# A change to a kernel

A Trainium2 kernel in raw Bass. Each change is traced through the code before it is run; then its result is given, and at the end why.

## The inputs

From the reference program:

~~~python
D_MODEL = 1024
BATCH = 1
SEQ = 1024
DEPTH = 2
N_MIXERS = 2
EXPAND = 2
D_INNER = EXPAND * D_MODEL
HEAD_SIZE = 64
N_HEADS = D_INNER // HEAD_SIZE
LORA_DECAY = 64
LORA_A = 64
LORA_V = 32
N_LERP = 6
CONV_WIDTH = 3
N_RWKV = (DEPTH + 1) // 2
N_CONV = DEPTH // 2
RMS_EPS = 1e-6
GN_EPS = 64e-5
L2_EPS = 1e-12
DEPTH_2 = 1
D_MIX = D_MODEL
ATT_HEADS = 8
ATT_HEAD_DIM = 64
ATT_WIDTH = ATT_HEADS * ATT_HEAD_DIM
KV_LATENT = 128
IDX_HEADS = 8
IDX_DIM = 32
TOPK_MAX = 256
Q_BLOCK = 128
SSM_WIDTH = D_MIX - ATT_WIDTH
GROUP_CH = 16
N_GROUPS = SSM_WIDTH // GROUP_CH
STATE = 64
DT_MIN = 0.001
DT_MAX = 0.1
LN_EPS = 1e-5
DEEPNORM_ALPHA = (2 * DEPTH_2) ** 0.25
DEEPNORM_BETA = (8 * DEPTH_2) ** -0.25
SPLITS = (ATT_WIDTH, KV_LATENT, IDX_HEADS * IDX_DIM, IDX_DIM, IDX_HEADS, ATT_WIDTH, SSM_WIDTH, SSM_WIDTH)
D_IN = sum(SPLITS)
_drawn_inputs = setup_inputs
def setup_inputs(seed=0):
    out = dict(first_inputs(seed))
    for name, value in second_inputs(seed + 1).items():
        if name != "x":
            out[name + "_2"] = value
    return out
def setup_inputs(seed=0):
    import zlib
    import numpy as np
    out = dict(_drawn_inputs(seed))
    spreads = {}
    factors = {'a_w1': 4.399,
     'a_w2': 4.371,
     'a_lnw': 4.951,
     'a_lnb': 4.961,
     'b_norm': 2.926,
     'final_norm': 2.872,
     'kv_norm_g_2': 8.0,
     'w_uk_2': 3.329,
     'w_uv_2': 2.762,
     'log_dt_2': 64.0,
     'a_re_2': 64.0,
     'a_im_2': 64.0,
     'b_re_2': 64.0,
     'b_im_2': 64.0,
     'c_re_2': 64.0,
     'c_im_2': 64.0,
     'b_glu_2': 64.0,
     'ln_b_2': 5.699}
    for name, (base, spread) in spreads.items():
        noise = np.random.default_rng([zlib.crc32(name.encode()), seed]).standard_normal(out[name].shape)
        drawn = base * np.exp(spread * noise) if base else spread * noise
        out[name] = __import__('jax').numpy.asarray(drawn.astype(out[name].dtype))
    for name, factor in factors.items():
        out[name] = (out[name] * factor).astype(out[name].dtype)
    return out
~~~

## The kernel

This version passes the check below. Parts that the changes do not touch are left out, as marked.

~~~python
import math
from contextlib import ExitStack
import concourse.bass as bass
from concourse import mybir
F32 = mybir.dt.float32
F32R = mybir.dt.float32r
ACT = mybir.ActivationFunctionType
ALU = mybir.AluOpType
P = 128
SEQ = 1024
D = 1024
DI = 2048
ND = D // P
NF = DI // P
HEAD = 64
HALF = 512
NHALF = SEQ // HALF
CH = 64
NCH = 4
PASS = NCH * CH
NPASS = HALF // PASS
CONV = 3
LORA = 64
RMS_EPS = 1e-6
GN_EPS = 64e-5
L2_EPS = 1e-12
DECAY = math.exp(-0.5)
class Semaphores(dict):
    def __init__(self, nc, prefix):
        self.nc, self.prefix = nc, prefix
    def __missing__(self, name):
        self[name] = self.nc.alloc_semaphore(self.prefix + name)
        return self[name]
    def give_back(self):
        self.nc.clear_and_free_semaphores(list(self.values()))
        self.nc.all_engine_barrier()
def build_constants(nc, sb, block, s, scratch, base):
    k = dict(base)
    per_head = ("diag", "center", "upper_incl", "upper", "neg16u", "neg16l", "neg32l", "neg64l")
    k.update((n, sb("const_" + n, [P, CH], F32)) for n in per_head)
    k["minus_half"] = sb("const_minus_half", [P, 1], F32)
    k.update((n, scratch[i]) for i, n in enumerate(("b16", "b32", "b64", "work")))
    k["chunk_keep"] = sb("const_chunk_keep", [P, PASS], F32)
    @block.gpsimd
    def _(pool):
        count = [0]
        def step(ins):
            count[0] += 1
            ins.then_inc(s["const_step"], 1)
            pool.wait_ge(s["const_step"], count[0])
        def select(t, compare, base, pattern, mult, fill, blocks=None):
            v = t[:, :] if blocks is None else t[:, :].rearrange("p (a b) -> p a b", b=blocks)
            step(nc.gpsimd.affine_select(out=v, in_=v, compare_op=compare, fill=fill, base=base,
                                         pattern=pattern, channel_multiplier=mult))
        step(nc.gpsimd.memset(k["ident"][:, :], 0.0))
        select(k["ident"], ALU.not_equal, 0, [[-1, P]], 1, 1.0)
        step(nc.gpsimd.memset(k["ones"][:, :], 1.0))
        for name, n in (("b16", 16), ("b32", 32), ("b64", 64)):
            t = k[name]
            step(nc.gpsimd.memset(t[:, :], 1.0))
            select(t, ALU.is_ge, 0, [[-n, P // n], [0, n]], 1, 0.0, n)
            select(t, ALU.is_ge, n - 1, [[n, P // n], [0, n]], -1, 0.0, n)
        def by_head(name, src):
            for hd in range(2):
                r = slice(hd * HEAD, (hd + 1) * HEAD)
                step(nc.gpsimd.tensor_copy(k[name][r, :], src[r, r]))
        by_head("diag", k["ident"])
        work = k["work"]
        step(nc.gpsimd.tensor_scalar(work[:, :], k["b64"][:, :], -1.0 / HEAD, 0.0, ALU.mult, ALU.add))
        step(nc.gpsimd.tensor_tensor(work[:, :], k["ident"][:, :], work[:, :], ALU.add))
        by_head("center", work)
        for name, base in (("upper_incl", 0), ("upper", -1)):
            step(nc.gpsimd.memset(work[:, :], 1.0))
            select(work, ALU.is_ge, base, [[1, P]], -1, 0.0)
            by_head(name, work)
        step(nc.gpsimd.tensor_scalar(work[:, :], k["b16"][:, :], -1.0, 0.0, ALU.mult, ALU.add))
        select(work, ALU.is_ge, -1, [[1, P]], -1, 0.0)
        by_head("neg16u", work)
        step(nc.gpsimd.tensor_scalar(work[:, :], k["b16"][:, :], -1.0, 0.0, ALU.mult, ALU.add))
        select(work, ALU.is_ge, -1, [[-1, P]], 1, 0.0)
        by_head("neg16l", work)
        step(nc.gpsimd.tensor_tensor(work[:, :], k["b16"][:, :], k["b32"][:, :], ALU.subtract))
        select(work, ALU.is_ge, -1, [[-1, P]], 1, 0.0)
        by_head("neg32l", work)
        step(nc.gpsimd.tensor_tensor(work[:, :], k["b32"][:, :], k["b64"][:, :], ALU.subtract))
        select(work, ALU.is_ge, -1, [[-1, P]], 1, 0.0)
        by_head("neg64l", work)
        step(nc.gpsimd.memset(k["minus_half"][:, :], -0.5))
        step(nc.gpsimd.memset(k["chunk_keep"][:, :], 1.0))
        nc.gpsimd.memset(k["chunk_keep"][:, 0:PASS:CH], 0.0).then_inc(s["const"], 1)
    return k
def rwkv_block(nc, d, yd, base):
    with ExitStack() as ctx:
        def sb(name, shape, dt=F32):
            return ctx.enter_context(nc.sbuf_tensor("a_" + name, shape, dt))
        s = Semaphores(nc, "a_")
        bank = [ctx.enter_context(nc.psum_tensor(f"a_bank{i}", [P, HALF], F32)) for i in range(8)]
        VEC = ("a_w0", "a_a0", "a_kk", "a_ka", "a_rk", "a_lnw", "a_lnb")
        W0, A0, KK, KA, RK, LNW, LNB, HW0, HA0, OMKA = range(10)
        NVEC = 10
        pcols = sb("pcols", [P, NVEC, NF])
        dcols = sb("dcols", [P, 7, ND])
        hT = sb("hT", [P, ND, PASS + 1])
# ... lines 104 to 110 stand in the diff
        taken = [0]
        def part(*shape):
            n = math.prod(shape)
            flat = scr[:, taken[0]:taken[0] + n]
            taken[0] += n
            if len(shape) == 1:
                return flat
            names = "abc"[:len(shape)]
            return flat.rearrange("p (" + " ".join(names) + ") -> p " + " ".join(names), **dict(zip(names, shape)))
        t = {n: part(PASS) for n in ("sg", "Ls", "eN", "eLp", "as", "ksq", "kk", "k2", "y", "ysq", "yn")}
        pair = [{n: part(PASS) for n in ("eL", "v", "bon", "gs")} for i in range(2)]
        for i in range(2):
            pair[i].update((n, part(NCH, CH)) for n in "BK")
            pair[i]["AR"] = part(NCH, 2, CH)
            pair[i]["pc"] = sb(f"p{i}_pc", [P, NVEC])
        trs = part(4, NCH, CH)
        tr = {n: trs[:, i, :, :] for i, n in enumerate("ABVK")}
        xtok = sb("xtok", [P, PASS // P, D])
        xx = [sb(f"xx{i}", [P, PASS]) for i in range(2)]
        ybuf = [sb(f"ybuf{i}", [P, PASS]) for i in range(2)]
        col2 = {n: sb("c2_" + n, [P, PASS // P]) for n in ("sum", "var", "rstd")}
        sc = {n: sb("sc_" + n, [P, NCH, CH]) for n in ("Arb", "Aak", "Ark", "M32", "M64")}
        iv1, iv2, pr12 = (sb(n, [P, 2, NCH, CH]) for n in ("iv_1", "iv_2", "pr_12"))
        iv = {"S1": iv1[:, 0, :, :], "E1": iv1[:, 1, :, :], "S2": iv2[:, 0, :, :], "E2": iv2[:, 1, :, :], "X": sb("iv_X", [P, NCH, CH])}
        iv["Z"], iv["Y"] = iv["S1"], iv["E1"]
        pr = {n: sb("pr_" + n, [P, NCH, CH]) for n in ("W0", "G", "H")}
        pr["P1"], pr["P2"] = pr12[:, 0, :, :], pr12[:, 1, :, :]
        col4 = {n: sb("c4_" + n, [P, NCH]) for n in ("sum", "var", "rstd")}
        dg = sb("dg", [P, NCH, CH])
        ln = sb("ln", [P, 2])
        S4 = sb("S4", [P, NCH + 1, CH])
        S_all = sb("S_all", [P, NF, CH])
        lwa1 = sb("lwa1", [P, ND, 2 * LORA])
        lwa1m = sb("lwa1m", [P, ND, 2 * LORA])
        ends = sb("ends", [P, 2, HALF])
        rows1 = ends[:, 0, 0:P]
        rows2 = ends[:, 0, P:2 * P]
        junk = ends[:, 0:2, :].rearrange("p a b -> p (a b)")
        x_tok = d["x"][0].rearrange("(h b q) n -> h q b n", h=SEQ // PASS, q=P)
        w_in = d["a_w_in"][0].rearrange("j (k q) n -> j q k n", q=P)
        with nc.Block() as block:
            k = build_constants(nc, sb, block, s, [ends[:, 1, i * P:(i + 1) * P] for i in range(4)], base)
            @block.sync
            def _(sp):
                for i, n in enumerate(VEC):
                    src = d[n][0] if n != "a_rk" else d[n][0].rearrange("h n -> (h n)")
                    sp.dma_start(rows1[i * NF:(i + 1) * NF, :], src.rearrange("(r c) -> r c", c=P)).then_inc(s["rows"], 16)
                sp.dma_start(rows2[0:ND, :], d["a_norm"][0].rearrange("(r c) -> r c", c=P)).then_inc(s["rows"], 16)
                sp.dma_start(rows2[ND:7 * ND, :], d["a_mu"][0].rearrange("j (r c) -> (j r) c", c=P)).then_inc(s["rows"], 16)
                sp.dma_start(lwa1[:, :, w_rows], d["a_w1"][0].rearrange("(k q) n -> q k n", q=P)).then_inc(s["lora1"], 16)
                sp.dma_start(lwa1[:, :, a_rows], d["a_a1"][0].rearrange("(k q) n -> q k n", q=P)).then_inc(s["lora1"], 16)
            @block.tensor
            def _(pe):
                pe.wait_ge(s["rows"], 16 * (len(VEC) + 2))
                pe.wait_ge(s["const"], 1)
                nv, nd = len(VEC) * NF, 7 * ND
                nc.tensor.transpose(bank[0][:, 0:nv], rows1[0:nv, :], k["ident"][0:nv, 0:nv]).then_inc(s["pg"], 1)
                nc.tensor.transpose(bank[1][:, 0:nd], rows2[0:nd, :], k["ident"][0:nd, 0:nd]).then_inc(s["cols"], 1)
            @block.vector
            def _(v):
                first = [("bd", 1), ("gs", 1), ("Yout", 1), ("tail", 2), ("Sc", 1), ("py", 1), ("prs", 1), ("var", 1)]
                first = [(s[name], count) for name, count in first]
                for i, (sem, count) in enumerate(first):
                    nc.vector.memset(iv["X"][:, 0, i:i + 1], 0.0).then_inc(sem, count)
# ... lines 175 to 181 stand in the diff
                nc.vector.memset(S4[:, 3, :], 0.0)
                nc.vector.memset(S4[:, 4, :], 0.0).then_inc(s["bdR"], 1)
                v.wait_ge(s["cols"], 1)
                nc.vector.tensor_copy(dcols[:, :, :].rearrange("p a b -> p (a b)"), bank[1][:, 0:7 * ND])
                nc.vector.tensor_copy(pcols[:, 0:7, :].rearrange("p a b -> p (a b)"), bank[0][:, 0:7 * NF]).then_inc(s["pcols"], 1)
                v.wait_ge(s["pcols"], 1)
                v.wait_ge(s["lora1"], 32)
                for cols, j in ((w_rows, 1), (a_rows, 4)):
                    nc.vector.tensor_tensor(lwa1m[:, :, cols], lwa1[:, :, cols], dcols[:, 1 + j, :].unsqueeze(2).to_broadcast([P, ND, LORA]), ALU.mult).then_inc(s["lora1m"], 1)
                v.wait_ge(s["lora1m"], 2)
                nc.vector.tensor_tensor(lwa1[:, :, :], lwa1[:, :, :], lwa1m[:, :, :], ALU.subtract)
                nc.vector.tensor_scalar(pcols[:, HW0, :], pcols[:, W0, :], 0.5, None, ALU.mult)
                nc.vector.tensor_scalar(pcols[:, HA0, :], pcols[:, A0, :], 0.5, None, ALU.mult)
                nc.vector.tensor_scalar(pcols[:, OMKA, :], pcols[:, KA, :], -1.0, 1.0, ALU.mult, ALU.add).then_inc(s["pcols"], 1)
            @block.scalar
            def _(act):
                act.wait_ge(s["const"], 1)
                nc.scalar.activation(t["y"][:, 0:1], k["ident"][:, 0:1], ACT.Copy).then_inc(s["bonus_out"], 1)
        BLOCKS = [(slice(g * 32, (g + 1) * 32), slice(g % 2 * 32, g % 2 * 32 + 32)) for g in range(4)]
        HEADS = [slice(i * HEAD, (i + 1) * HEAD) for i in range(2)]
        NPS = SEQ // PASS
        STEPS = NPS * NF
        def steps(first, step):
            first(0)
            for n in range(STEPS):
                step(n, n % 2, n % NF, n + 1 if n + 1 < STEPS else None, n - 1 if n else None)
        def prepared(n):
            ps, p = n // NF + 1, n % NF
            return (ps, p) if ps < NPS else (None, None)
        with nc.Block() as block:
            @block.sync
            def _(sp):
                def store(n):
                    sp.wait_ge(s["tail"], n + 3)
                    sp.dma_start(yd[n % NF * P:(n % NF + 1) * P, n // NF * PASS:(n // NF + 1) * PASS], ybuf[n % 2][:, :]).then_inc(s[f"yst{n % 2}"], 16)
                def load_x(ps):
                    if ps:
                        sp.wait_ge(s["xT"], ps * ND // 2)
                    sp.dma_start(xtok[:, :, :], x_tok[ps]).then_inc(s["xtok"], 16)
                load_x(0)
# ... lines 222 to 230 stand in the diff
                        store(m - 3)
                    if m % NF == 3 and m // NF + 1 < NPS:
                        load_x(m // NF + 1)
                    sp.wait_ge(s["pg"], m + 1)
                    sp.dma_start(wt[:, 3, :, :], w_in[3][:, :, cols]).then_inc(s["wg"], 16)
                    sp.wait_ge(s["pv"], m + 1)
                    sp.dma_start(wt[:, 2, :, :], w_in[2][:, :, cols]).then_inc(s["wv"], 16)
                for n in range(STEPS - 3, STEPS):
                    store(n)
                for i in range(2):
                    sp.wait_ge(s[f"yst{i}"], 16 * (STEPS // 2))
            @block.tensor
            def _(pe):
                mm, ident = nc.tensor.matmul, k["ident"]
                def turn_x(ps, i, bk):
                    pe.wait_ge(s["xsc"], ps + 1)
                    for c in (2 * i, 2 * i + 1):
                        for b in range(PASS // P):
                            o = c % 2 * PASS + b * P
                            r = nc.tensor.transpose(bank[bk][:, o:o + P], xtok[:, b, c * P:(c + 1) * P], ident[:, :])
                    r.then_inc(s["xT"], 1)
                def low_in(ps, lo, hi, bk=0):
                    for c in range(lo, hi):
                        pe.wait_ge(s["hTe"], ps * ND + c + 1)
                        mm(bank[bk][:, 0:PASS], lwa1[:, c, :], hT[:, c, 1:PASS + 1], start=(c == 0), stop=False)
                        r = mm(bank[bk][:, 0:PASS], lwa1m[:, c, :], hT[:, c, 0:PASS], start=False, stop=(c == ND - 1))
                    if hi == ND:
                        r.then_inc(s["lwa"], 1)
                def by_head(o, lhs, src):
                    for rows in HEADS:
                        r = mm(o[rows, :], lhs[rows, 0:HEAD], src[rows, :], start=True, stop=True)
                    return r
                turned = [ND // 2]
                def low_rank(m):
                    pe.wait_ge(s["wk"], (m + 1) * 48)
# ... lines 266 to 273 stand in the diff
                    return r
                def keys(m, lo, hi):
                    pe.wait_ge(s["lerps"], m // NF * ND + hi if m == 0 else (m // NF + 1) * ND)
                    r = project(bank[1][:, 0:PASS], 1, lerp[m // NF % 2]["k"], lo, hi)
                    if hi == ND:
                        r.then_inc(s["pk"], 1)
                def receptance(m, lo, hi):
                    if lo == 0:
                        pe.wait_ge(s["wr"], (m + 1) * 16)
                        pe.wait_ge(s["ta"], m + 1)
                    r = project(bank[0][:, 0:PASS], 0, lerp[m // NF % 2]["r"], lo, hi)
                    if hi == ND:
                        r.then_inc(s["prk"], 1)
                def gate(m, lo, hi):
                    if lo == 0:
                        pe.wait_ge(s["wg"], (m + 1) * 16)
                        pe.wait_ge(s["gs"], m + 1)
                    r = project(bank[2][:, 0:PASS], 3, lerp[m // NF % 2]["g"], lo, hi)
                    if hi == ND:
                        r.then_inc(s["pg"], 1)
                def vals(m, lo, hi):
                    if lo == 0:
                        pe.wait_ge(s["wv"], (m + 1) * 16)
                        pe.wait_ge(s["k2"], m + 1)
                    r = project(bank[1][:, 0:PASS], 2, lerp[m // NF % 2]["v"], lo, hi)
                    if hi == ND:
                        r.then_inc(s["pv"], 1)
                def key_norm(m):
                    there = m + 1
                    pe.wait_ge(s["ksq"], there)
                    by_head(bank[6][:, 0:PASS], base["ones"], t["ksq"]).then_inc(s["pss"], 1)
                def bonus_sum(m, e):
                    there = m + 1
# ... lines 307 to 313 stand in the diff
                        for rows in HEADS:
                            r = mm(bank[6][rows, c * CH:(c + 1) * CH], t["y"][rows, c * CH:(c + 1) * CH], dg[rows, c, :], start=True, stop=True)
                    r.then_inc(s["prs"], 1)
                def scores(e, c):
                    for rows in HEADS:
                        r = mm(bank[3][rows, c * 2 * CH:(c + 1) * 2 * CH], e["B"][rows, c, :], e["AR"][rows, c, :, :].rearrange("p w t -> p (w t)"), start=True, stop=True)
                    for rows in HEADS:
                        o = mm(bank[4][rows, c * CH:(c + 1) * CH], e["AR"][rows, c, 0, :], e["B"][rows, c, :], start=True, stop=True)
                    if c == NCH - 1:
                        r.then_inc(s["N"], 1)
                        o.then_inc(s["Mm"], 1)
                def first(m):
                    e = pair[m % 2]
                    for i in range(ND // 2):
                        turn_x(0, i, 2 + i)
                    pe.wait_ge(s["wk"], 48)
                    low_in(0, 0, ND, 6)
                    for c in range(ND):
                        keys(m, c, c + 1)
                    low_rank(m)
                    pe.wait_ge(s["lerps"], ND)
                    gate(m, 0, ND)
                    receptance(m, 0, ND)
                    vals(m, 0, ND)
                    key_norm(m)
                    bonus_sum(m, e)
                    pe.wait_ge(s["bd"], m + 2)
                    for c in range(NCH):
                        scores(e, c)
                def step(n, par, p, m, before):
                    bdt, e2 = pair[par], pair[1 - par]
                    ready = n + 1
                    def quad(bk, lhs, rhs, wide=CH, at=0):
                        for c in range(NCH):
                            for rows in HEADS:
                                r = mm(bank[bk][rows, at + c * wide:at + (c + 1) * wide], lhs[rows, c, :], rhs[rows, c, :], start=True, stop=True)
                        return r
                    def turn(bk, src, at=0, by=k["diag"]):
                        for c in range(NCH):
                            for rows in HEADS:
                                r = mm(bank[bk][rows, at + c * CH:at + (c + 1) * CH], src[rows, c, :], by[rows, :], start=True, stop=True)
                        return r
                    def blocks(bk, lhs, rhs, at=0):
                        for c in range(NCH):
                            for rows, cols in BLOCKS:
                                r = mm(bank[bk][rows, at + c * CH:at + (c + 1) * CH][:, cols], lhs[rows, c, cols], rhs[rows, c, cols], start=True, stop=True)
                        return r
                    def turn_blocks(bk, src, at=0):
                        for c in range(NCH):
                            for rows, cols in BLOCKS:
                                r = mm(bank[bk][rows, at + c * CH:at + (c + 1) * CH][:, cols], src[rows, c, cols], ident[rows, rows], start=True, stop=True)
                        return r
                    def corner(bk, lhs, rhs, inner):
                        for c in range(NCH):
                            for hd in range(2):
                                up, low = (slice(hd * HEAD + i * 32, hd * HEAD + (i + 1) * 32) for i in range(2))
                                src, left = (low, slice(0, 32)) if inner else (up, slice(0, 32))
                                r = mm(bank[bk][up, c * CH + 32:(c + 1) * CH], lhs[src, c, left], rhs[src, c, 32:CH], start=True, stop=True)
                        return r
                    def turn_upper(bk, src):
                        for c in range(NCH):
                            for hd in range(2):
                                up = slice(hd * HEAD, hd * HEAD + 32)
                                r = mm(bank[bk][up, c * CH:c * CH + 32], src[up, c, 0:32], ident[up, up], start=True, stop=True)
                        return r
                    def fill(what, lo, hi):
                        if m is not None:
                            what(m, lo, hi)
                    A, R = bdt["AR"][:, :, 0, :], bdt["AR"][:, :, 1, :]
                    V = bdt["v"][:, :].rearrange("p (c n) -> p c n", n=CH)
                    AR = bdt["AR"][:, :, :, :].rearrange("p c w t -> p c (w t)")
                    two = n + 2
                    pe.wait_ge(s["bonus_out"], two)
                    quad(5, bdt["K"], AR, 2 * CH).then_inc(s["Aak"], 1)
                    chained = n * NCH + 1
                    pe.wait_ge(s["Sc"], chained)
                    pe.wait_ge(s["vcp"], ready)
                    turn(7, A)
                    turn(7, bdt["B"], PASS).then_inc(s["trAB"], 1)
                    prep, at = prepared(n)
# ... lines 394 to 447 left out
                    if prep and 9 <= at <= 12:
                        pe.wait_ge(s["bdR"], m + 2)
                        turn_x(prep, at - 9, 0)
                        turned[0] += 1
                    if prep and at == 14:
                        pe.wait_ge(s["bdR"], m + 2)
                        low_in(prep, 0, 3)
                    pe.wait_ge(s["TT"], ready)
                    pe.wait_ge(s["X_zero"], ready)
                    pe.wait_ge(s["W0c"], ready)
                    quad(4, iv["X"], tr["A"])
                    quad(4, iv["X"], pr["W0"], at=PASS).then_inc(s["pP12"], 1)
                    fill(vals, 2, 5)
                    if prep and at == 14:
                        low_in(prep, 3, 6)
                    def heads(bk, at, c, lhs, rhs, start, stop):
                        for rows in HEADS:
                            r = mm(bank[bk][rows, at + c * CH:at + (c + 1) * CH], lhs[rows, c, :], rhs[rows, c, :], start=start, stop=stop)
                        return r
                    pe.wait_ge(s["P12"], ready)
                    quad(3, pr["P1"], tr["B"]).then_inc(s["pG"], 1)
                    if m is not None:
                        unit = m + 2
                        pe.wait_ge(s["bd"], unit)
                        pe.wait_ge(s["bonus_out"], unit)
                    for c in range(NCH):
                        heads(6, 0, c, tr["K"], tr["V"], True, False)
                        h = heads(6, 0, c, tr["B"], pr["P2"], False, True)
                    h.then_inc(s["pH"], 1)
                    if m is None:
                        pe.wait_ge(s["Ark_out"], ready)
                    quad(5, pr["P1"], sc["Arb"]).then_inc(s["pR"], 1)
                    fill(vals, 5, ND)
                    if prep and at == 14:
                        low_in(prep, 6, ND)
                    if m is not None:
                        gated = m + 2
                        pe.wait_ge(s["gs"], gated)
                    pe.wait_ge(s["G"], ready)
                    for c in range(NCH):
                        if c:
                            states = n * NCH + c + 1
                            pe.wait_ge(s["Sc"], states)
                        heads(7, 0, c, pr["G"], S4, True, True).then_inc(s["pS"], 1)
                        heads(2, 0, c, sc["Ark"], tr["V"], True, False)
                        heads(2, 0, c, sc["Arb"], pr["P2"], False, False)
                        if c == 0:
                            pe.wait_ge(s["R"], ready)
                        o = heads(2, 0, c, R, S4, False, True)
                        if c == NCH - 1:
                            o.then_inc(s["py"], 1)
                        if m is not None:
                            scores(e2, c)
                    if m is None:
                        normed(n)
                steps(first, step)
            @block.scalar
            def _(act):
                a = nc.scalar.activation
                def squares(ps):
                    act.wait_ge(s["xtok"], 16 * ps + 16)
                    for b in range(PASS // P):
                        n = ps * (PASS // P) + b
                        if n:
                            act.wait_ge(s["x2"], n)
                        a(junk, xtok[:, b, :], ACT.Square, accum_out=col2["sum"][:, b:b + 1]).then_inc(s["x2"], 1)
                def turned_x(ps, i, bk):
                    act.wait_ge(s["xT"], ps * (ND // 2) + i + 1)
                    act.wait_ge(s["hcol"], ps + 1)
                    for c in (2 * i, 2 * i + 1):
                        o = c % 2 * PASS
                        a(hT[:, c, 1:PASS + 1], bank[bk][:, o:o + PASS], ACT.Copy, scale=dcols[:, 0, c:c + 1]).then_inc(s["hTe"], 1)
                def low_out(ps, bk=0):
                    act.wait_ge(s["lwa"], ps + 1)
                    if ps:
                        act.wait_ge(s["pwa"], ps * NF)
                    a(hwa[a_rows, :], bank[bk][a_rows, 0:PASS], ACT.Copy)
                    a(hwa[w_rows, :], bank[bk][w_rows, 0:PASS], ACT.Tanh).then_inc(s["hwa"], 1)
                def rates(m, e):
                    act.wait_ge(s["pwa"], m + 1)
# ... lines 528 to 534 stand in the diff
                    a(e["eL"][:, :], t["Ls"][:, :], ACT.Exp, scale=-DECAY)
                    a(t["eN"][:, :], t["Ls"][:, :], ACT.Exp, scale=DECAY).then_inc(s["eLN"], 1)
                def keys(m, e):
                    act.wait_ge(s["pk"], m + 1)
                    a(t["ksq"][:, :], bank[1][:, 0:PASS], ACT.Square, scale=e["pc"][:, KK:KK + 1]).then_inc(s["ksq"], 1)
                    a(t["kk"][:, :], bank[1][:, 0:PASS], ACT.Copy, scale=e["pc"][:, KK:KK + 1]).then_inc(s["kr"], 1)
                def vals(m, e):
                    act.wait_ge(s["pv"], m + 2)
                    act.wait_ge(s["bv"], m + 1)
                    a(e["v"][:, :], bank[1][:, 0:PASS], ACT.Copy).then_inc(s["vcp"], 1)
                def bonus(m, e):
                    act.wait_ge(s["pbon"], m + 1)
                    a(e["bon"][:, :], bank[5][:, 0:PASS], ACT.Copy).then_inc(s["bonus_out"], 1)
                def gate(m, e):
                    act.wait_ge(s["pg"], m + 2)
                    act.wait_ge(s["tail"], m + 1)
                    a(e["gs"][:, :], bank[2][:, 0:PASS], ACT.Tanh, scale=0.5).then_inc(s["tg"], 1)
                def first(m):
                    e = pair[m % 2]
                    squares(0)
                    for i in range(ND // 2):
                        turned_x(0, i, 2 + i)
                    low_out(0, 6)
                    rates(m, e)
                    decays(m, e)
                    keys(m, e)
                    gate(m, e)
                    vals(m, e)
                    bonus(m, e)
                def step(n, par, p, m, before):
                    e = pair[1 - par]
                    def copy(tile, bk, done, scale=1.0):
                        return a(tile[:, :, :].rearrange("p a b -> p (a b)"), bank[bk][:, 0:PASS], ACT.Copy, scale=scale).then_inc(s[done], 1)
                    def four(bk):
                        return bank[bk][:, 0:PASS].rearrange("p (c n) -> p c n", n=CH)
                    def copy_two(tiles, bk, done, scale=1.0):
                        return a(tiles[:, :, :, :].rearrange("p w a b -> p (w a b)"), bank[bk][:, :], ACT.Copy, scale=scale).then_inc(s[done], 1)
                    ready = n + 1
                    act.wait_ge(s["trAB"], ready)
                    copy_two(trs[:, 0:2, :, :], 7, "trAB_out")
                    if m is not None:
                        rates(m, e)
                    act.wait_ge(s["pE2"], ready)
                    copy_two(iv2, 2, "S2E2")
                    act.wait_ge(s["pE4"], ready)
                    act.wait_ge(s["X1"], ready)
                    copy_two(iv1, 7, "S4E4")
                    if m is not None:
                        decays(m, e)
                    act.wait_ge(s["pE8"], ready)
                    copy(iv["E2"], 2, "E8")
                    if m is not None:
                        keys(m, e)
                    act.wait_ge(s["pZY"], 2 * n + 1)
                    copy_two(iv1, 4, "ZY")
                    act.wait_ge(s["trVK"], ready)
                    copy_two(trs[:, 2:4, :, :], 7, "trVK_out")
                    act.wait_ge(s["pZ"], ready)
                    a(iv["Z"][:, :, CH // 2:], four(4)[:, :, CH // 2:], ACT.Copy).then_inc(s["Zc"], 1)
                    act.wait_ge(s["pZY"], 2 * n + 2)
                    a(iv["Y"][:, :, 0:CH // 2], four(3)[:, :, 0:CH // 2], ACT.Copy).then_inc(s["ZY"], 1)
                    act.wait_ge(s["pW0"], ready)
                    copy(pr["W0"], 7, "W0c")
                    if m is not None:
                        bonus(m, e)
                        gate(m, e)
                    act.wait_ge(s["pP12"], ready)
                    copy_two(pr12, 4, "P12", scale=-1.0)
                    prep, at = prepared(n)
                    if prep and 9 <= at <= 12:
                        turned_x(prep, at - 9, 0)
                    if prep and at == 8:
                        squares(prep)
                    if m is not None:
                        vals(m, e)
                    if prep and at == 14:
                        low_out(prep)
                    act.wait_ge(s["py"], n + 2)
                    act.wait_ge(s["prs"], n + 1)
                    act.wait_ge(s["var"], n + 1)
                    for c in range(NCH):
                        cols = slice(c * CH, (c + 1) * CH)
                        o = a(t["ysq"][:, cols], bank[2][:, cols], ACT.Square, accum_out=col4["sum"][:, c:c + 1])
# ... lines 618 to 659 left out
            def _(v):
# ... lines 661 to 681 left out
                def columns(m, e, p):
                    ts(e["pc"][:, :], pcols[:, :, p], 1.0, None, ALU.mult).then_inc(s["pc"], 1)
                def rates(m, e):
# ... lines 685 to 688 left out
                    v.wait_ge(s["ta"], m + 1)
# ... lines 690 to 693 left out
                    v.wait_ge(s["pc"], m + 1)
                    ts(t["k2"][:, :], t["as"][:, :], e["pc"][:, KA:KA + 1], e["pc"][:, OMKA:OMKA + 1], ALU.mult, ALU.add).then_inc(s["kf"], 1)
# ... lines 696 to 710 left out
                def bonus_keys(m, e):
                    v.wait_ge(s["prk"], m + 2)
                    stt(e["bon"][:, :], bank[0][:, 0:PASS], e["pc"][:, RK:RK + 1], t["k2"][:, :], ALU.mult, ALU.mult).then_inc(s["rkp"], 1)
# ... lines 714 to 728 left out
                def first(m):
# ... lines 730 to 735 left out
                    rates(m, e)
# ... lines 737 to 741 left out
                def step(n, par, p, m, before):
# ... lines 743 to 799 left out
                    if m is not None:
                        rates(m, e2)
# ... lines 802 to 840 left out
                    tt(pr["H"][:, :, :], four(6), ends(), ALU.mult).then_inc(s["H"], 1)
                    v.wait_ge(s["pR"], ready)
                    tt(e["AR"][:, :, 1, :], e["AR"][:, :, 1, :], four(5), ALU.add).then_inc(s["R"], 1)
                    v.wait_ge(s["H"], ready)
                    for c in range(NCH):
                        v.wait_ge(s["pS"], n * NCH + c + 1)
                        stt(S4[:, c + 1, :], bank[7][:, c * CH:(c + 1) * CH], e["eL"][:, (c + 1) * CH - 1:(c + 1) * CH], pr["H"][:, c, :], ALU.mult, ALU.add).then_inc(s["Sc"], 1)
# ... lines 848 to 857 left out
        def sb(name, shape, dt=F32):
            return ctx.enter_context(nc.sbuf_tensor("m_" + name, shape, dt))
        s = Semaphores(nc, "m_")
        bank = [ctx.enter_context(nc.psum_tensor(f"m_bank{i}", [P, HALF], F32)) for i in range(4)]
# ... lines 862 to 984 left out
def conv_block(nc, d, xT, rs, base):
    with ExitStack() as ctx:
        def sb(name, shape, dt=F32):
            return ctx.enter_context(nc.sbuf_tensor("b_" + name, shape, dt))
        s = Semaphores(nc, "b_")
        bank = [ctx.enter_context(nc.psum_tensor(f"b_bank{i}", [P, HALF], F32)) for i in range(6)]
# ... lines 991 to 1003 left out
        cols = sb("cols", [P, 2 * ND + CONV * NF])
        taps = cols[:, 2 * ND:2 * ND + CONV * NF].rearrange("p (j f) -> p j f", f=NF)
# ... lines 1006 to 1037 left out
        with nc.Block() as block:
# ... lines 1039 to 1056 left out
            def _(pe):
                pe.wait_ge(s["rows"], 48)
                nc.tensor.transpose(bank[0][:, 0:nrow], rows[0:nrow, :], base["ident"][0:nrow, 0:nrow]).then_inc(s["cols"], 1)
# ... lines 1060 to 1081 left out
            def _(act):
# ... lines 1083 to 1091 left out
                def chunk(h, f, more):
# ... lines 1093 to 1100 left out
                    nc.scalar.activation(acc[:, :], cu[:, 0:HALF], ACT.Copy, scale=tap[:, 0:1]).then_inc(s["tap0"], 1)
# ... lines 1102 to 1106 left out
                    nc.scalar.activation(th[:, :], bank[3][:, :], ACT.Tanh, scale=0.5).then_inc(s["th"], 1)
# ... lines 1108 to 1142 left out
            def _(v):
                tt, ts, stt = nc.vector.tensor_tensor, nc.vector.tensor_scalar, nc.vector.scalar_tensor_tensor
                v.wait_ge(s["cols"], 1)
                nc.vector.tensor_copy(cols[:, :], bank[0][:, 0:nrow]).then_inc(s["out1"], 1)
# ... lines 1147 to 1151 left out
                def normed(h, c):
# ... lines 1153 to 1155 left out
                    stt(ht[c % 2][:, :], xT[:, c, tokens(h)], cols[:, c:c + 1], rs[:, tokens(h)], ALU.mult, ALU.mult).then_inc(s["ht"], 1)
# ... lines 1157 to 1224 left out
                for c in range(ND):
                    m = stt(xT[:, c, :], xT[:, c, :], cols[:, ND + c:ND + c + 1], rs[:, :], ALU.mult, ALU.mult)
# ... lines 1227 to 1255 left out
def s5_block(nc, d, xT, base, mixed, latent, gate_a):
    w_in = d["w_in_2"][0].rearrange("(k q) n -> q k n", q=P)
    with ExitStack() as outer:
        y2 = outer.enter_context(nc.sbuf_tensor("s_y2", [P, SUB, SSM], F32))
        with ExitStack() as ctx:
            def sb(name, shape, dt=F32):
                return ctx.enter_context(nc.sbuf_tensor("s_" + name, shape, dt))
# ... lines 1263 to 1421 left out
            with nc.Block() as block:
# ... lines 1423 to 1432 left out
                def _(pe):
                    def project(gb, i, lo, hi):
# ... lines 1435 to 1441 left out
                        if hi == STEPS:
                            m.then_inc(s["proj"], 1)
                    STEPS = ND * NHALF
                    beside = [(1, 0, 5), (1, 5, 10), (1, 10, 16), (2, 0, 4), (2, 4, 8), (2, 8, 12), (2, 12, 16)]
                    with pe.Fori(0, GRP // GB) as gb:
                        project(gb, 0, 0, STEPS)
# ... lines 1448 to 1482 left out
                def _(act):
                    with act.Fori(0, GRP // GB) as gb:
# ... lines 1485 to 1487 left out
                        nc.scalar.activation(mixed[:, bass.ds(gb, 1), :].rearrange("p o n -> p (o n)"), proj[:, :], ACT.Copy, scale=AD ** -0.5).then_inc(s["proj_out"], 1)
# ... lines 1489 to 1495 left out
                        for l in range(LEVELS):
# ... lines 1497 to 1500 left out
                            for g in range(GB):
                                m = nc.scalar.activation(rt[l % 2][:, g, :], base["ident"][:, :], ACT.Copy, scale=a4[:, kr, g:g + 1])
# ... lines 1503 to 1555 left out
        with ExitStack() as ctx:
            def sb(name, shape, dt=F32):
                return ctx.enter_context(nc.sbuf_tensor("g_" + name, shape, dt))
            s = Semaphores(nc, "g_")
            bank = [ctx.enter_context(nc.psum_tensor(f"g_bank{i}", [P, SEQ], F32)) for i in range(4)]
            NE = SSM // P
# ... lines 1562 to 1565 left out
            bias = sb("bias", [P, 2 * NE])
# ... lines 1567 to 1570 left out
            with nc.Block() as block:
# ... lines 1572 to 1577 left out
                def _(pe):
# ... lines 1579 to 1587 left out
                    for j in range(SUB):
# ... lines 1589 to 1596 left out
                        if j == SUB // 2:
                            pe.wait_ge(s["bias"], 1)
# ... lines 1599 to 1601 left out
                    pe.wait_ge(s["bias"], 1)
# ... lines 1603 to 1615 left out
                def _(act):
                    for j in range(SUB):
# ... lines 1618 to 1621 left out
                        nc.scalar.activation(g1[j % 2][:, :], g1[j % 2][:, :], ACT.Tanh).then_inc(s["th"], 1)
                    for e in range(NE):
# ... lines 1624 to 1627 left out
                        nc.scalar.activation(th[:, :], bank[1][:, :], ACT.Tanh, scale=0.5, bias=hbias[:, NE + e:NE + e + 1]).then_inc(s["out1"], 1)
# ... lines 1629 to 1631 left out
                        nc.scalar.activation(sg[:, :], bank[2 + e % 2][:, :], ACT.Tanh, scale=0.5).then_inc(s["tg"], 1)
                @block.vector
                def _(v):
                    tt, ts, stt = nc.vector.tensor_tensor, nc.vector.tensor_scalar, nc.vector.scalar_tensor_tensor
                    v.wait_ge(s["bT"], 1)
                    nc.vector.tensor_copy(bias[:, :], bank[3][:, 0:2 * NE]).then_inc(s["bias"], 1)
                    v.wait_ge(s["bias"], 1)
                    ts(hbias[:, :], bias[:, :], 0.5, None, ALU.mult).then_inc(s["hbias"], 1)
# ... lines 1640 to 1650 left out
                    for e in range(NE):
# ... lines 1652 to 1654 left out
                        stt(th[:, :], bank[0][:, :], bias[:, e:e + 1], th[:, :], ALU.add, ALU.mult).then_inc(s["val"], 1)
# ... lines 1656 to 1662 left out
def attention_block(nc, d, xT, base, mixed, latent, gaT):
    with ExitStack() as ctx:
        def sb(name, shape, dt=F32):
            return ctx.enter_context(nc.sbuf_tensor("t_" + name, shape, dt))
# ... lines 1667 to 1678 left out
        with ExitStack() as sub:
# ... lines 1680 to 1687 left out
            with nc.Block() as block:
# ... lines 1689 to 1725 left out
                def _(act):
                    nc.scalar.activation(sg[:, :], latent[:, 0, :], ACT.Square).then_inc(s["csq"], 1)
                    nc.scalar.activation(qiT, qiT, ACT.Copy, scale=IDIM ** -0.5)
# ... lines 1729 to 1733 left out
                    for k in range(NQ):
                        if k >= 2:
                            act.wait_ge(s["ga"], k - 1)
                        nc.scalar.activation(gt[k % 2][:, :], gaT[:, k, :], ACT.Tanh, scale=0.5).then_inc(s["tga"], 1)
# ... lines 1738 to 1758 left out
        with ExitStack() as sub:
# ... lines 1760 to 1778 left out
            with nc.Block() as block:
# ... lines 1780 to 1840 left out
                def _(act):
                    def softmax(k):
# ... lines 1843 to 1845 left out
                        nc.scalar.activation(p, p, ACT.Exp, bias=nmx[:, h:h + 1], accum_out=den[:, h:h + 1]).then_inc(s["exp"], 1)
                    def normalise(k):
# ... lines 1848 to 1852 left out
                        nc.scalar.activation(att[:, h * AD:(h + 1) * AD], po[1][:, 0:AD], ACT.Copy, scale=den[:, h:h + 1]).then_inc(s["att"], 1)
                    softmax(0)
                    for k in range(SLOTS):
# ... lines 1856 to 1874 left out
                        if k < ISLOTS:
                            act.wait_ge(s["rl"], k + 1)
                            nc.scalar.activation(logits, logits, ACT.Copy, scale=wi[:, b + B0, h:h + 1]).then_inc(s["wrl"], 1)
# ... lines 1878 to 1908 left out
                def _(v):
                    tt, ts, stt = nc.vector.tensor_tensor, nc.vector.tensor_scalar, nc.vector.scalar_tensor_tensor
                    ch = Chain(v, s["v"])
                    def softmax(k):
# ... lines 1913 to 1921 left out
                        nc.vector.tensor_tensor_reduce(out=sm[k % 2][:, 0:n], in0=big[k % 2][:, 0:n], in1=mb[b % 2][:, 0:n], scale=1.0, scalar=LEAST,
# ... lines 1923 to 1959 left out
def output_block(nc, d, xT, base, mixed, out):
    with ExitStack() as ctx:
        def sb(name, shape, dt=F32):
            return ctx.enter_context(nc.sbuf_tensor("o_" + name, shape, dt))
        s = Semaphores(nc, "o_")
        bank = [ctx.enter_context(nc.psum_tensor(f"o_bank{i}", [P, D], F32)) for i in range(2)]
# ... lines 1966 to 1971 left out
        with nc.Block() as block:
# ... lines 1973 to 2000 left out
            def _(act):
                for b in range(NB):
# ... lines 2003 to 2009 left out
                    nc.scalar.activation(sq[:, :], r[b % 2][:, :], ACT.Square, bias=q[:, 1:2], accum_out=q[:, 2:3]).then_inc(s["var"], 1)
# ... lines 2011 to 2044 left out
_INS = ["x", "a_norm", "a_mu", "a_w_in", "a_w0", "a_w1", "a_w2", "a_a0", "a_a1", "a_a2", "a_kk", "a_ka", "a_rk",
# ... lines 2046 to 2063 left out
~~~

## The check

Each version is built for the chip and then run in the instruction-level simulator with its race detector on. The run must end, and the outputs must be finite and agree with the reference within bounds. A version can fail by a data race, a semaphore race, a deadlock, NaN or inf, wrong values, a read of memory that it has not written, or a refusal by the build. The simulator fills memory that was never written with NaN and refuses most reads of bytes that still belong to an earlier tile.

## Change 1, to the kernel above

~~~diff
--- before.py
+++ after.py
@@ -104,7 +104,7 @@
         lerps = sb("lerps", [P, 2, 4, ND, PASS])
         lerp = [{n: lerps[:, b, i, :, :] for i, n in enumerate("rkvg")} for b in range(2)]
         wt = sb("wt", [P, 4, ND, P])
-        lwa2 = sb("lwa2", [2 * LORA, 2, P])
+        lwa2 = sb("lwa2", [2 * LORA, P])
         hwa = sb("hwa", [2 * LORA, PASS])
         w_rows, a_rows = slice(0, LORA), slice(LORA, 2 * LORA)
         scr = sb("scr", [P, 2 * 2 * NF * P])
@@ -175,7 +175,6 @@
                 nc.vector.memset(S_all[:, :, :], 0.0)
                 for i in (2, 4):
                     nc.vector.memset(bank[i][:, :], 0.0)
-                nc.vector.memset(lwa2[:, :, :], 0.0).then_inc(s["lwa2_zero"], 1)
                 nc.vector.memset(S4[:, 0, :], 0.0).then_inc(s["prk"], 1)
                 nc.vector.memset(S4[:, 1, :], 0.0).then_inc(s["pv"], 1)
                 nc.vector.memset(S4[:, 2, :], 0.0).then_inc(s["bv"], 1)
@@ -222,9 +221,8 @@
                 for m in range(STEPS):
                     cols = slice(m % NF * P, (m % NF + 1) * P)
                     sp.wait_ge(s["prk"], m + 1)
-                    sp.wait_ge(s["lwa2_zero"], 1)
-                    sp.dma_start(lwa2[w_rows, 0, :], d["a_w2"][0][:, cols]).then_inc(s["wk"], 16)
-                    sp.dma_start(lwa2[a_rows, 1, :], d["a_a2"][0][:, cols]).then_inc(s["wk"], 16)
+                    sp.dma_start(lwa2[w_rows, :], d["a_w2"][0][:, cols]).then_inc(s["wk"], 16)
+                    sp.dma_start(lwa2[a_rows, :], d["a_a2"][0][:, cols]).then_inc(s["wk"], 16)
                     sp.dma_start(wt[:, 1, :, :], w_in[1][:, :, cols]).then_inc(s["wk"], 16)
                     sp.dma_start(wt[:, 0, :, :], w_in[0][:, :, cols]).then_inc(s["wr"], 16)
                     if m >= 3:
@@ -266,8 +264,9 @@
                     pe.wait_ge(s["bdR"], m + 1)
                     pe.wait_ge(s["hwa"], m // NF + 1)
                     pe.wait_ge(s["hTe"], 2 * turned[0])
-                    mm(bank[0][:, 0:PASS], lwa2[:, 0, :], hwa[:, :], start=True, stop=True)
-                    mm(bank[0][:, PASS:], lwa2[:, 1, :], hwa[:, :], start=True, stop=True).then_inc(s["pwa"], 1)
+                    pe.wait_ge(s["H"], m)
+                    mm(bank[0][:, 0:PASS], lwa2[w_rows, :], hwa[w_rows, :], start=True, stop=True)
+                    mm(bank[6][:, 0:PASS], lwa2[a_rows, :], hwa[a_rows, :], start=True, stop=True).then_inc(s["pwa"], 1)
                 def project(o, j, src, lo, hi):
                     for c in range(lo, hi):
                         r = mm(o, wt[:, j, c, :], src[:, c, :], start=(c == 0), stop=(c == ND - 1))
@@ -307,7 +306,8 @@
                     pe.wait_ge(s["rkp"], there)
                     by_head(bank[5][:, 0:PASS], base["ones"], e["bon"]).then_inc(s["pbon"], 1)
                 def normed(n):
-                    there, copied = n + 1, n + 2
+                    there, copied, rates = n + 1, n + 2, min(n + 2, STEPS)
+                    pe.wait_ge(s["ta"], rates)
                     pe.wait_ge(s["diag"], there)
                     pe.wait_ge(s["Yout"], copied)
                     for c in range(NCH):
@@ -528,7 +528,7 @@
                     act.wait_ge(s["pc"], m + 1)
                     act.wait_ge(s["bd"], m + 1)
                     a(t["sg"][:, :], bank[0][:, 0:PASS], ACT.Tanh, bias=e["pc"][:, HW0:HW0 + 1], scale=0.5).then_inc(s["tw"], 1)
-                    a(t["as"][:, :], bank[0][:, PASS:], ACT.Tanh, bias=e["pc"][:, HA0:HA0 + 1], scale=0.5).then_inc(s["ta"], 1)
+                    a(t["as"][:, :], bank[6][:, 0:PASS], ACT.Tanh, bias=e["pc"][:, HA0:HA0 + 1], scale=0.5).then_inc(s["ta"], 1)
                 def decays(m, e):
                     act.wait_ge(s["Lp"], m + 1)
                     a(t["eLp"][:, :], t["eLp"][:, :], ACT.Exp, scale=-DECAY)
~~~

### Trace

1. The hunks in order.
 - `lwa2` shrinks from `[128, 2, P]` to `[128, P]`.
 - The setup memset of `lwa2`, with its increment of `lwa2_zero`, goes.
 - The SP loop drops `wait_ge(s["lwa2_zero"], 1)`. Its two DMAs now target `lwa2[w_rows, :]` and `lwa2[a_rows, :]`.
 - `low_rank(m)` gains `pe.wait_ge(s["H"], m)`. Its two matmuls now contract over 64 rows each, one into bank 0 columns 0:256 and one into bank 6 columns 0:256.
 - `normed(n)` gains `pe.wait_ge(s["ta"], min(n + 2, STEPS))`.
 - ACT `rates` reads the second half from `bank[6][:, 0:PASS]`.

2. Shapes and bytes. `lwa2` loses 128 fp32 columns, 512 bytes a partition, so space only falls. `d["a_w2"][0][:, cols]` is 64 by 128 and fits rows 0:64; `a_a2` fits rows 64:128. Both sets of rows are written by DMA, and `low_rank` waits for `wk >= (m + 1) * 48`, three DMAs of 16 per block. For m=0 that is 48 and for m=1 it is 96. The three DMAs for block 1 are issued only after `prk >= 2` and those for block 2 only after `prk >= 3`, which `receptance(1)` raises, so 96 needs all six to have landed. No unwritten byte of `lwa2` is read, and the zero memset is no longer needed, since each matmul contracts only its own rows.

3. Values. Before, `lwa2[:, 0, :]` held `a_w2` on rows 0:64 and zeros below, so the product was `a_w2.T @ hwa[0:64]`. The new `lwa2[w_rows, :]` against `hwa[w_rows, :]` is the same product. The second matmul starts at partition 64 on both operands and is likewise equal. ACT writes `hwa[a_rows]`, then `hwa[w_rows]`, with `hwa` incremented on the second; `low_rank` waits for that count as before.

4. Row tiles. The two matmuls use different row groups and could overlap in the array. The Trainium skill's PSUM page forbids two row tiles from entering one bank at once; here the outputs go to banks 0 and 6, so that concern closes. Each output has 256 fp32 columns, half a 2 KiB bank.

5. Bank 6 in the prologue. `low_in(0, 0, ND, 6)` writes it, and ACT `low_out(0, 6)` reads it and increments `hwa`. `low_rank(0)` waits for `hwa >= 1`, so its write to bank 6 follows that read. Its new wait is `H >= 0`, met at once. ACT `rates(0)` raises `tw` to 1 and `ta` to 1. `key_norm(0)` writes bank 6 only after `ksq >= 1`, and the `ksq` activation follows `rates(0)` on ACT's strict FIFO, with a semaphore on its completion. The prologue holds.

6. Can the new wait on `H` be met in the steps? Its increments come first. The printed DVE line is `tt(pr["H"][:, :, :], four(6), ends(), ALU.mult).then_inc(s["H"], 1)`, once in each step. The setup list `bd, gs, Yout, tail, Sc, py, prs, var` does not contain `H`, and neither do the S4 memsets that prime `prk, pv, bv, bdR`. DVE then waits `v.wait_ge(s["H"], ready)` for its own write. `ready` is also used in `pR`, which PE raises once a step from 0, so it cannot exceed n+1. If `H` had another earlier increment, that own wait would pass before `pr["H"]` was written. So `H` is n before step n's instruction and n+1 after it.

7. Who needs `low_rank` in step 0? Here n=0 and m=1. ACT step 0 begins with `wait_ge(s["trAB"], 1)`, `copy_two(...)`, then `rates(1, e)`, whose first line is `act.wait_ge(s["pwa"], 2)`. `pwa` stands at 1 after the prologue. The second increment comes only from the second call of `low_rank`, for block 1. The call site lies in lines left out, but its placement can be bounded: ACT passes this wait before `copy_two(pr12, 4, "P12", ...)`, and PE waits for `P12 >= 1` before it issues `quad(3, pr["P1"], ...)` and the bank 6 matmuls that raise `pH`. So the call must precede those in PE's stream, or the program would already hang.

8. The new line in that call is `pe.wait_ge(s["H"], 1)`. `H` is 0 then. Reaching 1 takes DVE's step 0 instruction, which reads bank 6, filled by the matmuls behind `P12`. Could DVE get there without them? Even its own program order forbids it: step 0 on DVE holds `rates(1, e2)`, with the printed `v.wait_ge(s["ta"], m + 1)`, i.e. `ta >= 2`, ahead of the `H` line. `ta` reaches 2 only from ACT `rates(1)`, which sits behind `pwa >= 2`.

9. The cycle is therefore: PE at `H >= 1`, needing DVE's step 0 product; DVE at `ta >= 2`, needing ACT; ACT at `pwa >= 2`, needing PE. A hidden argument other than the block number is tested too: the same function waits `wk >= (m + 1) * 48` for block m's weights, so block 1 must pass 1. An earlier call site would only make `H >= 1` harder to meet.

10. Middle and last trips, for comparison: step 20 has m=21 and would want `H >= 21`, while only 20 exist before that step's own product. Step 62 would want 63 with 62 present. The wait is one step ahead everywhere, not just at the edge. Neither is reached.

11. The new wait in `normed`. For n=0 it wants `ta >= 2`; for n=62 and n=63 of STEPS=64 it wants 64, and `ta` ends at 64, so the cap is reachable in itself. The call inside the step is left out, so whether its count covers the newest ACT read of bank 6 cannot be settled from the printed lines. It would matter only past step 0.

12. Weighing. The narrowed tile, the removed memset and the split matmul look sound. The wait on `H` closes a three-engine loop in step 0 on every schedule, before any possible ordering fault over bank 6 could show. The forecast is a hang with PE held at `H >= 1`.

Verdict before the run: it deadlocks (chance of passing: 4 in 100).

### Result

The version deadlocked.

~~~text
DeadlockException: Deadlock detected!
simulate(): machine quiescent with 13 timeline(s) still parked — deadlock:
  Core 0: PE waits for DVE, DVE waits for PE.
  The program has branches, so an instruction said to be still to come may never run.
  Core 0: PE is stuck at I-1084 (Matmult, kernel.py:268): a_H (Sem135) is 0 and must be >= 1. DVE I-33230 (TensorTensor, kernel.py:841) would add 1, but comes 36 instructions after I-33171, where DVE is stuck; 63 more instructions would add to it.
  Core 0: DVE is stuck at I-33171 (EventSemaphore, just before kernel.py:775): a_pX2 (Sem152) is 0 and must be >= 1. PE I-1146 (Matmult, kernel.py:359) would add 1, but comes 58 instructions after I-1084, where PE is stuck; 63 more instructions would add to it.
  Core 0: ACT is stuck at I-29398 (EventSemaphore, just before kernel.py:530): a_pwa (Sem136) is 1 and must be >= 2. PE I-1085 (Matmult, kernel.py:269) would add 1, but comes 1 instruction after I-1084, where PE is stuck; 62 more instructions would add to it.
  Core 0: PL is stuck at I-32617 (EventSemaphore, just before kernel.py:627): a_vcp (Sem146) is 1 and must be >= 2. ACT I-29434 (Activation, kernel.py:544) would add 1, but comes 22 instructions after I-29398, where ACT is stuck; 62 more instructions would add to it.
  Core 0: SP is stuck at I-235 (DMACopy, kernel.py:224): a_prk (Sem114) is 2 and must be >= 3. PE I-1244 (Matmult, kernel.py:272) would add 1, but comes 150 instructions after I-1084, where PE is stuck; 62 more instructions would add to it.
~~~

## Trying a fix

Steps 6 to 9 of the trace found it. PE is stuck at I-1084 with `a_H` 0, wanted 1; ACT's `a_pwa` is 1, wanted 2, behind PE's I-1085. Block m is prepared in step m - 1, so only m - 1 products exist. The new `ta` count in `normed` likely carries the same one-step slip.

~~~diff
--- before.py
+++ after.py
@@ -265,5 +265,5 @@
                     pe.wait_ge(s["hwa"], m // NF + 1)
                     pe.wait_ge(s["hTe"], 2 * turned[0])
-                    pe.wait_ge(s["H"], m)
+                    pe.wait_ge(s["H"], max(m - 1, 0))
                     mm(bank[0][:, 0:PASS], lwa2[w_rows, :], hwa[w_rows, :], start=True, stop=True)
                     mm(bank[6][:, 0:PASS], lwa2[a_rows, :], hwa[a_rows, :], start=True, stop=True).then_inc(s["pwa"], 1)
@@ -307,5 +307,5 @@
                     by_head(bank[5][:, 0:PASS], base["ones"], e["bon"]).then_inc(s["pbon"], 1)
                 def normed(n):
-                    there, copied, rates = n + 1, n + 2, min(n + 2, STEPS)
+                    there, copied, rates = n + 1, n + 2, min(n + 3, STEPS)
                     pe.wait_ge(s["ta"], rates)
                     pe.wait_ge(s["diag"], there)
~~~

Step 0 now asks for `H >= 0`, and step n for the n products already promised, so the loop opens while bank 6's last `H` read stays ordered. In step n `normed(n - 1)` now asks for `ta >= n + 2`, the read of the block just projected. The risk is its left-out call site: if it stands before `low_rank`, this count hangs in step 1, and an earlier read of bank 6 would be uncovered too. Chance of passing: 70 in 100.

The patched version passed the check.

The run confirms that `max(m - 1, 0)` opens the loop; it was not run on a chip. It cures the hang and keeps the split product. The larger `ta` count in `normed` rests on a guess about left-out lines and was not tested alone: the pass shows that it does not hang, not that it is needed. It may add more order than required. "Steps 6 to 9" includes step 9, which places DVE wrongly: it stood at `a_pX2`.

## Why change 1 failed

The rule, from the code and the message, is that a wait cannot ask for an increment that depends on work behind it in the waiting engine's own stream. Before the change both products went to bank 0, so `low_rank` had no wait on `H`. A chip would hang too: the Trainium skill says matmuls start and complete in program order, and only weight loads are pulled ahead.

The trace in hindsight. The forecast was right. Steps 6 to 8 decided it. Step 9 is false in "DVE at `ta >= 2`, needing ACT": DVE stood earlier, at `a_pX2 >= 1`, needing PE I-1146. Step 12's "three-engine loop" exists as a dependency, since the `H` line also lies behind `ta >= 2` in DVE's stream, but it is not the loop that stopped the run: the message gives "PE waits for DVE, DVE waits for PE". Step 7 bounded the left-out call site by inference, and the message confirms that PE stopped there. Step 11's doubt about `normed` stays open: the patched version passed with the larger count there, so its run does not say whether the original count was enough.

To carry over. When a change adds a wait on a once-per-step semaphore to work issued one step ahead, count that semaphore at the first step and check whether the requested increment depends on later instructions of the waiting engine.
